# A change to a kernel

A Trainium2 kernel in raw Bass. Each change is traced through the code before it is run; then its result is given, and at the end why.

## The inputs

From the reference program:

~~~python
D_MODEL = 2048
BATCH = 1
SEQ = 512
DEPTH = 1
MIX_W = D_MODEL
POOL_W = MIX_W // 4
POOL_WINDOWS = (2, 4, 8, 16)
POOL_GROUP = POOL_W // len(POOL_WINDOWS)
GLA_W = MIX_W // 4
GLA_HEADS = 4
GLA_DV = GLA_W // GLA_HEADS
GLA_DK = GLA_DV // 2
GLA_RANK = 16
GLA_GATE_NORM = 16.0
GLA_CHUNK = 64
NSA_W = MIX_W // 2
NSA_HEAD_DIM = 64
NSA_HEADS = NSA_W // NSA_HEAD_DIM
NSA_GROUPS = 4
NSA_KV_W = NSA_GROUPS * NSA_HEAD_DIM
CMP_BLOCK = 32
CMP_STRIDE = 16
CMP_HIDDEN = 256
SLC_BLOCK = 64
N_SELECT = 16
WINDOW = 512
NSA_QBLOCK = 32
FORCE_BONUS = 100.0
FFN_HIDDEN = -(-8 * D_MODEL // (3 * 256)) * 256
EPS = 1e-6
IN_SIZES = (
    POOL_W,
    GLA_HEADS * GLA_DK,
    GLA_HEADS * GLA_DK,
    GLA_W,
    GLA_W,
    GLA_RANK,
    NSA_W,
    NSA_KV_W, NSA_KV_W,
    NSA_KV_W, NSA_KV_W,
    NSA_KV_W, NSA_KV_W,
    NSA_HEADS * 3,
)
IN_W = sum(IN_SIZES)
kernel_name = 'hybrid_pool_gla_nsa_block'
_drawn_inputs = setup_inputs
def setup_inputs(seed: int = 0) -> dict:
    key = jax.random.key(seed)
    ks = jax.random.split(key, 20)
    f32 = jnp.float32
    nrm = lambda k, shape, scale: jax.random.normal(k, shape, f32) * scale
    L, D = DEPTH, D_MODEL
    return {
        'x': nrm(ks[0], (BATCH, SEQ, D), 1.0),
        'c': nrm(ks[1], (BATCH, D), 1.0),
        'norm_mix_gain': 1.0 + nrm(ks[2], (L, D), 0.05),
        'norm_ffn_gain': 1.0 + nrm(ks[3], (L, D), 0.05),
        'w_mod': nrm(ks[4], (L, D, 6 * D), 0.5 * D ** -0.5),
        'b_mod': nrm(ks[5], (L, 6 * D), 0.02),
        'w_in': nrm(ks[6], (L, D, IN_W), D ** -0.5),
        'w_out': nrm(ks[7], (L, MIX_W, D), MIX_W ** -0.5),
        'pool_w': nrm(ks[8], (L, len(POOL_WINDOWS), POOL_GROUP, POOL_GROUP), POOL_GROUP ** -0.5),
        'pool_scale': 1.0 + nrm(ks[9], (L, POOL_W), 0.1),
        'gla_w_gk_up': nrm(ks[10], (L, GLA_RANK, GLA_HEADS * GLA_DK), GLA_RANK ** -0.5),
        'gla_b_gk': nrm(ks[11], (L, GLA_HEADS * GLA_DK), 0.02),
        'gla_norm_gain': 1.0 + nrm(ks[12], (L, GLA_DV), 0.05),
        'nsa_q_gain': 1.0 + nrm(ks[13], (L, NSA_HEAD_DIM), 0.05),
        'nsa_k_gain': 1.0 + nrm(ks[14], (L, 3, NSA_HEAD_DIM), 0.05),
        'nsa_cmp_pos': nrm(ks[15], (L, 2, CMP_BLOCK, NSA_HEAD_DIM), 0.02),
        'nsa_cmp_w1': nrm(ks[16], (L, 2, CMP_BLOCK * NSA_HEAD_DIM, CMP_HIDDEN), (CMP_BLOCK * NSA_HEAD_DIM) ** -0.5),
        'nsa_cmp_w2': nrm(ks[17], (L, 2, CMP_HIDDEN, NSA_HEAD_DIM), CMP_HIDDEN ** -0.5),
        'w_ffn_in': nrm(ks[18], (L, D, 2 * FFN_HIDDEN), D ** -0.5),
        'w_ffn_out': nrm(ks[19], (L, FFN_HIDDEN, D), FFN_HIDDEN ** -0.5),
    }
def setup_inputs(seed=0):
    import zlib
    import numpy as np
    out = dict(_drawn_inputs(seed))
    spreads = {}
    factors = {'norm_mix_gain': 4.135,
     'norm_ffn_gain': 3.877,
     'pool_scale': 4.072,
     'gla_w_gk_up': 3.573,
     'gla_b_gk': 38.889,
     'gla_norm_gain': 8.0,
     'nsa_q_gain': 8.0,
     'nsa_k_gain': 8.0,
     'nsa_cmp_pos': 34.26}
    for name, (base, spread) in spreads.items():
        noise = np.random.default_rng([zlib.crc32(name.encode()), seed]).standard_normal(out[name].shape)
        drawn = base * np.exp(spread * noise) if base else spread * noise
        out[name] = jnp.asarray(drawn.astype(out[name].dtype))
    for name, factor in factors.items():
        out[name] = (out[name] * factor).astype(out[name].dtype)
    return out
~~~

## The kernel

This version passes the check below. Parts that the changes do not touch are left out, as marked.

~~~python
from contextlib import ExitStack
import numpy as np
import concourse.bass as bass
from concourse import mybir
P = 128
D = 2048
S = 512
T = S // P
KD = D // P
U = 512
FFN = -(-8 * D // (3 * 256)) * 256
FG = FFN // (4 * P)
H, G, DH = 16, 4, 64
R = H // G
NCMP = 32
CST = 16
LH = 4
LEVELS = (64, 32, 16, 8, 4, 2, 1)
# ... lines 19 to 32 stand in the diff
ACT = mybir.ActivationFunctionType
AX = mybir.AxisListType
class Chain:
    def __init__(self, eng, sem):
        self.eng, self.sem, self.n, self.off = eng, sem, 0, 0
    def __call__(self, ins):
        self.n += 1
        ins.then_inc(self.sem, 1)
        self.eng.wait_ge(self.sem, self.off + self.n)
    def enter(self, i, per):
        self.start, self.per, self.off = self.n, per, i * per
    def leave(self, count):
        assert self.n - self.start == self.per, (self.n - self.start, self.per)
        self.n, self.off = self.start + count * self.per, 0
def layer_kernel(nc, xt, wstream, mstream, vecs, rows, tabs, cmp_tab, up, pool_w, w1, w2, out):
    with ExitStack() as ctx:
        def sem(name):
            return ctx.enter_context(nc.semaphore(name))
        place = [16512]
        def at(name, shape, dt=F32, offset=None):
            size = int(np.prod(shape[1:])) * 4
            if offset is None:
                offset = place[0]
                place[0] += -(-size // 32) * 32
            assert offset + size <= 229344, name
            return nc.alloc_sbuf_tensor_at(name, shape, dt, offset=offset)
        raw = at("raw", [P, RAW, U])
        whi = at("whi", [P, SPLIT, U], F32R)
        wlo = at("wlo", [P, SPLIT, U], F32R)
        ident = at("ident", [P, P])
        ones = at("ones", [P, P])
        vec = at("vec", [P, V_END])
        cact = at("cact", [P, KD])
        modc = at("modc", [P, 96])
        acol = at("acol", [P, KD])
        ss = at("ss", [P, 16])
        rstd = at("rstd", [P, 16])
        pbase = place[0]
        KB = 1024
        xs_base = pbase + 56 * KB
# ... lines 73 to 82 left out
        xs = at("xs", [P, 2, G, 544], F32, xs_base)
# ... lines 84 to 97 left out
        hmH = at("hmH", [P, KD, S], F32R, abase)
        hmL = at("hmL", [P, KD, S], F32R, abase + KD * S * 4)
        xT = at("xT", [P, KD, S], F32, pbase)
        xsq = at("xsq", [P, 2, S], F32, pbase + KD * S * 4)
# ... lines 102 to 108 stand in the diff
        qd[1], kd[1] = at("qd1", [P, 2, S]), at("kd1", [P, 2, S])
        gsq = at("gsq", [P, T, S], F32, pbase + 32 * KB)
        poolD = at("poolD", [P, 4, S], F32, pbase + 24 * KB)
        place[0] = pbase + 40 * KB
# ... lines 113 to 153 left out
        huL = at("huL", [P, 4, S], F32R, pbase + 4 * (KD * S + 4 * S))
        x1sq = at("x1sq", [P, 2, S], F32, tab_base)
        fvar = at("fvar", [P, S], F32, tab_base + 4 * 2 * S)
        gsil = at("gsil", [P, 2, S], F32, tab_base + 4 * 3 * S)
        hfull = at("hfull", [P, 2, S], F32, tab_base + 4 * 5 * S)
# ... lines 159 to 164 stand in the diff
        x_landed, small_landed = [sem(f"x_landed{i}") for i in range(4)], sem("small_landed")
        act_own, dve_own = sem("act_own"), sem("dve_own")
        sq_ready, sq_summed, var_ready, std_ready = sem("sq_ready"), sem("sq_summed"), sem("var_ready"), sem("std_ready")
        xn_ready = sem("xn_ready")
        cact_ready = sem("cact_ready")
        mod_used, mod_summed, hm_ready = sem("mod_used"), sem("mod_summed"), sem("hm_ready")
        mod_pe, mod_read, hm_full, hm_hi = (sem(n) for n in ("mod_pe", "mod_read", "hm_full", "hm_hi"))
        gla_const, nsa_const, dist_landed = sem("gla_const"), sem("nsa_const"), sem("dist_landed")
        w1_landed, w2_landed = sem("w1_landed"), sem("w2_landed")
# ... lines 174 to 179 left out
        xs_shift, bd_zeroed, c_saved, c_gt, c_hid, c_hsaved, c_out, c_dve, c_act = (
            sem(n) for n in ("xs_shift", "bd_zeroed", "c_saved", "c_gt", "c_hid", "c_hsaved", "c_out", "c_dve", "c_act"))
        qk_var, qk_std, qk_norm = (sem(n) for n in ("qk_var", "qk_std", "qk_norm"))
        n_qk, n_tr, n_trs = sem("n_qk"), sem("n_tr"), sem("n_trs")
        s_psum, s_saved, p_ready, pt_psum, pt_saved, pv_done = (sem(n) for n in (
            "s_psum", "s_saved", "p_ready", "pt_psum", "pt_saved", "pv_done"))
        cs_psum, cs_ready, cp_ready, cpt_psum, cpt_saved, cpv_done, o_saved = (sem(n) for n in (
            "cs_psum", "cs_ready", "cp_ready", "cpt_psum", "cpt_saved", "cpv_done", "o_saved"))
        m_psum, m_hi, m_lo, mixed = sem("m_psum"), sem("m_hi"), sem("m_lo"), sem("mixed")
        x1_landed, x1_ready, x1_sq, x1_summed, u_ready, f_var, f_std, f_v, f_hi, f_ready = (sem(n) for n in (
            "x1_landed", "x1_ready", "x1_sq", "x1_summed", "u_ready", "f_var", "f_std", "f_v", "f_hi", "f_ready"))
        gate_done, gate_saved, up_saved, h_hi, h_lo, y_done, y_added = (sem(n) for n in (
# ... lines 192 to 198 stand in the diff
                if wait:
                    sp.wait_ge(unit_ready, 2 * j - 6)
                sp.dma_start(raw[:, 2 * slot:2 * slot + 2, :].rearrange("p a b -> p (a b)"),
                             wstream[bass.ds(j * P, P), :]).then_inc(raw_landed[slot], 16)
            def load_mod(m, slot, wait=True, shared=False):
                if wait:
                    sp.wait_ge(mod_used, m - 3)
                    if shared:
                        sp.wait_ge(mod_pe, m - 3)
                sp.dma_start(modw[:, slot, :], mstream[bass.ds(m * P, P), :]).then_inc(mod_landed[slot], 16)
            sp.dma_start(vec[:, :], vecs).then_inc(small_landed, 16)
            sp.dma_start(ident[:, :], tabs[:, 0:P]).then_inc(small_landed, 16)
            sp.dma_start(ones[:, :], tabs[:, P:2 * P]).then_inc(small_landed, 16)
# ... lines 212 to 227 stand in the diff
            with sp.Fori(0, 4) as i:
                for s in range(4):
                    load_units(4 * i + 58 + s, (s + 2) % 4)
                    load_mod(8 * i + 64 + 2 * s, 2 * s % 4)
# ... lines 232 to 258 left out
        def _(pool):
            def low_parts(first, stop):
                with pool.Fori(first, stop) as i:
                    for r in range(8):
                        s = r % SPLIT
                        pool.wait_ge(unit_hi, 8 * i + r + 1)
                        nc.gpsimd.tensor_tensor(wlo[:, s, :], raw[:, r, :], whi[:, s, :].bitcast(F32),
                                                ALU.subtract).then_inc(unit_ready, 1)
            TT = nc.gpsimd.tensor_tensor
            def low_part(u):
# ... lines 269 to 275 stand in the diff
                q_gain = row[:, R_QG:R_QG + DH].unsqueeze(1).to_broadcast([P, T * R, DH])
                TT(qn[:, :, :].rearrange("p t (r d) -> p (t r) d", d=DH),
                   q_tok[:, bass.ds(g, 1), :, :].rearrange("p g t (r d) -> p (g t r) d", d=DH), q_gain, ALU.mult)
# ... lines 279 to 296 left out
        def used(u):
            return u + SPLIT
        @block.tensor
        def _(pe):
            def passes(acc, xa, xb, wa, wb, x_stationary, first, last):
                for n, (xo, wo) in enumerate(((xa, wa), (xb, wa), (xa, wb))):
                    lhs, rhs = (xo, wo) if x_stationary else (wo, xo)
                    ins = nc.tensor.matmul(acc, lhs, rhs, start=first and n == 0, stop=last and n == 2)
                return ins
            def token_block(u0, xH, xL, nk, bank, free, after, shifted):
                for k in range(nk):
                    s = k % SPLIT
                    pe.wait_ge(unit_ready, u0 + (k + 1))
                    for t in range(T):
# ... lines 311 to 317 stand in the diff
                        if t == T - 1:
                            ins.then_inc(unit_used, 1)
# ... lines 320 to 357 stand in the diff
                                 stop=k == KD - 1).then_inc(sq_summed, 1)
            def square_pair(d):
                sum_squares(2 * d)
                sum_squares(2 * d + 1)
# ... lines 362 to 369 stand in the diff
                for j in range(4):
# ... lines 371 to 390 stand in the diff
                ins.then_inc(pe_gla, 1)
# ... lines 392 to 475 left out
            def beside(n):
                if n == 0:
                    gate_inputs()
                elif n < 5:
                    level_part(0, n - 1)
                elif 10 <= n < 38:
                    level_part(1 + (n - 10) // 4, (n - 10) % 4)
                elif n == 39:
                    decayed_keys()
                elif 40 <= n < 44:
                    linear_attention(n - 40)
                elif 48 <= n < 52:
                    pool_windows(n - 48)
                elif 52 <= n < 56:
                    pool_mix(n - 52)
                elif 66 <= n < 74:
                    compress(0, 2 * (n - 66))
                elif n == 75:
                    pe.wait_ge(c_hsaved, 1)
                    pe.wait_ge(w2_landed, 16)
                    for m in range(2):
                        ins = nc.tensor.matmul(ps[:, 6, 0:DH], hid[:, m, :], w2s[:, 0, m, :], start=m == 0, stop=m == 1)
                    ins.then_inc(c_out, 1)
                elif n == 78:
                    pe.wait_ge(c_dve, 1)
                    nc.tensor.transpose(ps[:, 7, 0:P], kcn[:, :, :].rearrange("p a b -> p (a b)"),
                                        ident[:, :]).then_inc(c_out, 1)
                elif 79 <= n < 87:
                    compress(1, 2 * (n - 79))
                elif 88 <= n < 92:
                    g = n - 88
                    pe.wait_ge(c_act, g + 1)
                    pe.wait_ge(c_dve, 2)
                    for m in range(2):
                        ins = nc.tensor.matmul(ps[:, 6 + g % 2, 0:DH], hrep[:, m, :], w2s[:, 1, m, :],
                                               start=m == 0, stop=m == 1)
                    ins.then_inc(c_out, 1)
                elif n in (100, 106, 112, 118):
                    if n == 100:
# ... lines 515 to 526 stand in the diff
            NU = len(units)
            with pe.Fori(0, G) as g:
# ... lines 529 to 673 left out
        def _(act):
            A = nc.scalar.activation
            def split(rounds, first, stop):
                for k in range(first, stop):
                    if k % 2 == 0:
                        act.wait_ge(raw_landed[k % 8 // 2], 16 * rounds + 16 * (k // 8 + 1))
                    act.wait_ge(unit_used, 8 * rounds + (k + 1))
                    A(whi[:, k % SPLIT, :], raw[:, k % 8, :], ACT.Copy).then_inc(unit_hi, 1)
            act.wait_ge(small_landed, 48)
            A(cact[:, :], vec[:, V_C:V_C + KD], ACT.Silu).then_inc(cact_ready, 1)
            for k in range(KD):
# ... lines 685 to 687 left out
                    act.wait_ge(sq_summed, k - 1)
# ... lines 689 to 733 stand in the diff
                    ins = A(q_tok[:, 2 * (i - 6):2 * (i - 5), t, :], ps[:, t, :].rearrange("p (g d) -> p g d", g=2),
                            ACT.Copy)
                ins.then_inc(proj_saved, 1)
# ... lines 737 to 745 left out
            def beside(n):
# ... lines 747 to 776 left out
                elif n == 46:
                    act.wait_ge(var_ready, 2)
                    A(rstd[:, :], ss[:, :], ACT.Sqrt).then_inc(std_ready, 1)
                elif 48 <= n < 52:
# ... lines 781 to 786 stand in the diff
                    act.wait_ge(pool_pe, 5 + g)
                    A(poolT[:, g, :], ps[:, 4 + g, :], ACT.Copy,
                      scale=vec[:, V_PSC + g:V_PSC + g + 1]).then_inc(pool_act, 1)
# ... lines 790 to 815 left out
                elif n == 102:
                    act.wait_ge(qk_var, 1)
                    A(rk[:, :, :], rk[:, :, :], ACT.Sqrt).then_inc(qk_std, 1)
                elif n == 120:
# ... lines 820 to 834 stand in the diff
            act.wait_ge(qk_var, 3)
            A(rq[:, 1, :], rq[:, 1, :], ACT.Sqrt).then_inc(qk_std, 1)
            units = [(t, r, b) for t in range(T) for r in range(R) for b in range(2)]
            with act.Fori(0, G) as g:
                act.wait_ge(kz_zeroed, 1)
                for a in range(2):
                    half = slice(a * 64, (a + 1) * 64)
# ... lines 842 to 845 left out
                for b in range(2):
                    act.wait_ge(n_tr, 4 * g + b + 3)
                    for a in range(2):
                        half = slice(a * 64, (a + 1) * 64)
# ... lines 850 to 879 left out
            for k in range(KD):
                if k < 4:
                    src = poolT[:, k, :]
                else:
                    act.wait_ge(m_psum, k - 3)
                    src = ps[:, 4 + k % 4, :]
# ... lines 886 to 950 left out
        def _(dve):
            own = Chain(dve, dve_own)
            V = nc.vector
            V.memset(rstd[:, :], 0.0).then_inc(unit_used, SPLIT)
            V.memset(macc[:, :], 0.0).then_inc(mod_read, 1)
            dve.wait_ge(mod_read, 1)
# ... lines 957 to 963 stand in the diff
                ins = V.scalar_tensor_tensor(out=macc[:, :], in0=src, scalar=scal, in1=macc[:, :],
                                             op0=ALU.mult, op1=ALU.add)
                if e == 0:
                    own(ins)
                else:
                    ins.then_inc(mod_used, 1)
                    dve.wait_ge(mod_used, 8 * q + (d + 1))
            def add_mod(q):
# ... lines 972 to 1025 stand in the diff
                                vec[:, bass.ds(V_B + 32 + 4 * (q - 8), 4)], ALU.add).then_inc(mod_read, 1)
                dve.wait_ge(mod_read, q + 2)
# ... lines 1028 to 1076 left out
            def copies(l):
                for t in range(T):
                    dve.wait_ge(lev_att, 4 * l + t + 1)
                    mask = gmask[:, l:l + 1, :].bitcast(U32).to_broadcast([P, LH, P])
                    src = ps[:, 4 + t, :].rearrange("p (h i) -> p h i", h=LH)
# ... lines 1082 to 1126 left out
            dve.wait_ge(std_ready, 2)
            own(V.reciprocal(rstd[:, :], rstd[:, :]))
            dve.wait_ge(o_copied, T)
            for t in range(T):
                o = v_tok[:, t, :].rearrange("p (h d) -> p h d", h=LH)
                own(V.tensor_tensor(o, o, rstd[:, 4 * t:4 * t + 4].unsqueeze(2).to_broadcast([P, LH, P]), ALU.mult))
                own(V.tensor_tensor(o, o, row[:, R_GLA:R_GLA + P].unsqueeze(1).to_broadcast([P, LH, P]), ALU.mult))
                dve.wait_ge(g_silu, t + 1)
# ... lines 1135 to 1144 stand in the diff
            dve.wait_ge(dve_gla, 6)
            for v in range(2):
                if v:
                    dve.wait_ge(c_hid, 1)
                for i in range(16):
                    src = xs[:, v, :, 2 * i:2 * i + 512].rearrange("p g (n s) -> p g n s", s=CST)[:, :, :, 0]
                    V.tensor_scalar(gt[:, i, :].rearrange("p (g n) -> p g n", g=G), src,
                                    vec[:, V_POS + 16 * v + i:V_POS + 16 * v + i + 1], None, ALU.add).then_inc(c_gt, 1)
# ... lines 1153 to 1340 left out
def shape_tables():
# ... lines 1342 to 1344 left out
    for w in POOL_WINDOWS:
        inside = (s_ <= t_) & (s_ > t_ - w)
        own = (s_ == t_).astype(np.float32)
# ... lines 1348 to 1359 left out
    cmp_tab = bias.reshape(T, P, H * NCMP).transpose(1, 0, 2).reshape(P, T * H * NCMP)
    return tabs, slopes, np.ascontiguousarray(cmp_tab)
def lay_out(a):
    w_in, w_out, w_f, w_y = a["w_in"][0], a["w_out"][0], a["w_ffn_in"][0], a["w_ffn_out"][0]
# ... lines 1364 to 1377 stand in the diff
    gate = [column_tile(w_f, c) for c in range(4 * FG)]
    up = [column_tile(w_f, 4 * FG + c) for c in range(4 * FG)]
    def down(g):
        return np.concatenate([column_tile(w_y[4 * P * g:4 * P * (g + 1)], d) for d in range(KD)])
# ... lines 1382 to 1388 left out
    parts.append(down(FG - 1))
# ... lines 1390 to 1404 stand in the diff
        "xt": a["x"][0].T.reshape(KD, P, S).transpose(1, 0, 2).reshape(P, KD * S), "wstream": stream, "mstream": mstream, "vecs": vecs, "rows": rows,
        "tabs": tabs, "cmp_tab": cmp_tab,
        "up": a["gla_w_gk_up"][0], "pool_w": a["pool_w"][0].transpose(1, 0, 2).reshape(P, 4 * P),
        "w1": a["nsa_cmp_w1"][0].reshape(2, KD, P, 2 * P).transpose(0, 2, 1, 3).reshape(2, P, KD * 2 * P),
# ... lines 1409 to 1421 left out
~~~

## The check

Each version is built for the chip and then run in the instruction-level simulator with its race detector on. The run must end, and the outputs must be finite and agree with the reference within bounds. A version can fail by a data race, a semaphore race, a deadlock, NaN or inf, wrong values, a read of memory that it has not written, or a refusal by the build. The simulator fills memory that was never written with NaN and refuses most reads of bytes that still belong to an earlier tile. The race detector takes semaphore waits and drains, with what follows from them, as order. Queue order serves between TensorE's matmuls and transposes, except in the row-tile case below; on another engine it does not order a compute instruction's write after an earlier compute instruction's read, whatever the distance. It also counts as data races, when nothing orders them, two engines on one PSUM bank and 32-partition quadrant, reads included; two matmuls from different row tiles of one tiling mode into one bank and quadrant; and two Pool instructions in which different Q7 cores both read or both write the same 16 partitions, the cores being counted from each operand's start partition. A wait on an engine's compute instruction covers its earlier compute instructions. Most reads of SBUF or PSUM bytes last written under another tensor's name are refused, padding included.

## Change 1, to the kernel above

~~~diff
--- before.py
+++ after.py
@@ -19,14 +19,14 @@
 POOL_WINDOWS = (2, 4, 8, 16)
 EPS = 1e-6
 FAR = 1e30
-UNITS_IN = 16 + 4 + 8 * KD
+UNITS_IN = 28 + 7 * KD + 8
 UNITS_OUT = 4 * KD
 UNITS_FFN = 2 * KD + 16
 UNITS = UNITS_IN + UNITS_OUT + FG * UNITS_FFN
 RAW = 8
 SPLIT = 4
 V_C, V_GMIX, V_GFFN, V_B, V_GKB, V_PSC, V_SLOPE, V_POS, V_END = 0, 16, 32, 48, 144, 146, 150, 166, 198
-M_SHA, M_SCA, M_GA, M_SCF, M_SHF, M_GF = 0, 16, 32, 48, 64, 80
+M_GA, M_SCF, M_SHF, M_GF = 32, 48, 64, 80
 R_QG, R_KG, R_GLA, R_END = 0, 64, 256, 384
 F32, F32R, U32 = mybir.dt.float32, mybir.dt.float32r, mybir.dt.uint32
 ALU = mybir.AluOpType
@@ -102,7 +102,10 @@
         xvar = at("xvar", [P, S], F32, pbase + (KD + 2) * S * 4)
         xrstd = at("xrstd", [P, S], F32, pbase + (KD + 3) * S * 4)
         modw = at("modw", [P, 4, 2 * U], F32, qk_base)
+        modx = at("modx", [P, 4, 2 * U], F32, xs_base)
         macc = at("macc", [P, U], F32, lg_base)
+        pacc = [at(f"pacc{i}", [P, U], F32, pbase + (40 + 2 * i) * KB) for i in range(2)]
+        pacc2 = [at(f"pacc2{i}", [P, U // 2], F32, pbase + (44 + i) * KB) for i in range(2)]
         place[0] = pbase + 24 * KB
         qd, kd = [None, None], [None, None]
         qd[0], kd[0] = at("qd0", [P, 2, S]), at("kd0", [P, 2, S])
@@ -159,6 +162,8 @@
         ps = ctx.enter_context(nc.psum_tensor("ps", [P, 8, U], F32))
         raw_landed = [sem(f"raw_landed{i}") for i in range(4)]
         mod_landed = [sem(f"mod_landed{i}") for i in range(4)]
+        pre_landed = [sem(f"pre_landed{i}") for i in range(8)]
+        mod_scaled, mod_pool, mod_sums, kc_saved = (sem(n) for n in ("mod_scaled", "mod_pool", "mod_sums", "kc_saved"))
         unit_hi, unit_ready, unit_used = sem("unit_hi"), sem("unit_ready"), sem("unit_used")
         dve_steps = sem("dve_steps")
         tile_done, proj_saved = sem("tile_done"), sem("proj_saved")
@@ -192,7 +197,16 @@
             "gate_done", "gate_saved", "up_saved", "h_hi", "h_lo", "y_done", "y_added"))
         stored, kz_zeroed = sem("stored"), sem("kz_zeroed")
         block = ctx.enter_context(nc.Block())
-        U_LG, U_N, U_OUT, U_FFN = 16, 20, UNITS_IN, UNITS_IN + UNITS_OUT
+        U_N, U_OUT, U_FFN = 28, UNITS_IN, UNITS_IN + UNITS_OUT
+        def block_units(i):
+            return 8 if i == 3 else KD
+        def block_start(i):
+            return U_N + KD * i - (8 if i > 3 else 0)
+        def tiles_before(i):
+            return 4 + 3 * i - (2 if i > 3 else 0)
+        UNIT_STEPS = (4, 6, 7, 9, 10, 12, 13)
+        def pre_tile(m):
+            return modw[:, m % 8, :] if m % 8 < 4 else modx[:, m % 8 - 4, :]
         @block.sync
         def _(sp):
             def load_units(j, slot, wait=True):
@@ -212,16 +226,25 @@
             for n in range(4):
                 sp.dma_start(xT[:, 4 * n:4 * n + 4, :].rearrange("p a b -> p (a b)"),
                              xt[:, 4 * n * S:(4 * n + 4) * S]).then_inc(x_landed[n], 16)
-            for m in range(4):
-                load_mod(m, m, wait=False)
+            def load_pre(m):
+                if m >= 8:
+                    sp.wait_ge(mod_used, m - 7)
+                    sp.wait_ge(mod_pe, m - 7)
+                    sp.wait_ge(mod_pool, m - 7)
+                sp.dma_start(pre_tile(m), mstream[m * P:(m + 1) * P, :]).then_inc(pre_landed[m % 8], 16)
+            for m in range(8):
+                load_pre(m)
             for j in range(4):
                 load_units(j, j, wait=False)
-            with sp.Fori(1, 16) as i:
+            for m in range(8, 64):
+                load_pre(m)
+                if m in (20, 24, 34, 38, 41, 44, 47, 50, 53, 57, 61):
+                    j = 4 + (20, 24, 34, 38, 41, 44, 47, 50, 53, 57, 61).index(m)
+                    load_units(j, j % 4)
+            load_units(15, 3)
+            with sp.Fori(0, 10) as i:
                 for s in range(4):
-                    load_mod(4 * i + s, s, shared=True)
-            with sp.Fori(0, 13) as i:
-                for s in range(4):
-                    load_units(4 * i + 4 + s, s)
+                    load_units(4 * i + 16 + s, s)
             load_units(56, 0)
             load_units(57, 1)
             sp.wait_ge(c_hid, 2)
@@ -269,7 +292,27 @@
                 pool.wait_ge(unit_hi, u + 1)
                 TT(wlo[:, u % SPLIT, :], raw[:, u % 8, :], whi[:, u % SPLIT, :].bitcast(F32),
                    ALU.subtract).then_inc(unit_ready, 1)
-            low_parts(0, U_OUT // 8)
+            def add_scaled(m):
+                q, d = m // 8, m % 8
+                if d == 0 and q >= 2:
+                    pool.wait_ge(mod_sums, q - 1)
+                pool.wait_ge(mod_scaled, m + 1)
+                src = pre_tile(m)[:, U // 2:U]
+                if d == 0:
+                    ins = nc.gpsimd.tensor_copy(pacc2[q % 2][:, :], src)
+                else:
+                    pool.wait_ge(mod_pool, m)
+                    ins = TT(pacc2[q % 2][:, :], pacc2[q % 2][:, :], src, ALU.add)
+                ins.then_inc(mod_pool, 1)
+            for u in range(4):
+                low_part(u)
+            for m in range(64):
+                add_scaled(m)
+                if m >= 16 and (m % 16) in UNIT_STEPS:
+                    low_part(4 + 7 * (m // 16 - 1) + UNIT_STEPS.index(m % 16))
+            for u in range(25, 32):
+                low_part(u)
+            low_parts(4, U_OUT // 8)
             for u in range(U_OUT // 8 * 8, U_OUT):
                 low_part(u)
             def gains(g):
@@ -311,7 +354,7 @@
                         if k == 0:
                             pe.wait_ge(*free(t))
                             if shifted:
-                                pe.wait_ge(xs_shift, t + 1)
+                                pe.wait_ge(xs_shift, 3 + min(t, 1))
                         tok = slice(t * P, (t + 1) * P)
                         ins = passes(ps[:, bank + t, :], xH[:, k, tok], xL[:, k, tok], whi[:, s, :], wlo[:, s, :],
                                      True, k == 0, k == nk - 1)
@@ -320,38 +363,46 @@
                         elif k == nk - 1:
                             ins.then_inc(tile_done, 1)
                     after(k)
-            def column_block(u0, xH, xL, free, x_ready, bank, after=None):
-                for k in range(KD):
-                    s = k % SPLIT
-                    pe.wait_ge(unit_ready, u0 + (k + 1))
-                    pe.wait_ge(*x_ready(k))
-                    for c in range(4):
-                        if k == 0:
-                            pe.wait_ge(*free(c))
-                        col = slice(c * P, (c + 1) * P)
-                        ins = passes(ps[:, bank + c, :], xH[:, k, :], xL[:, k, :], whi[:, s, col], wlo[:, s, col],
-                                     False, k == 0, k == KD - 1)
-                        if c == 3:
-                            ins.then_inc(unit_used, 1)
-                        elif k == KD - 1:
-                            ins.then_inc(tile_done, 1)
-                    if after is not None:
-                        after(k)
+            def value_block(u0, after):
+                for j in range(8):
+                    s = j % SPLIT
+                    pe.wait_ge(unit_ready, u0 + (j + 1))
+                    for kk in range(2):
+                        k = 2 * j + kk
+                        for c in range(2):
+                            if k == 0:
+                                pe.wait_ge(proj_saved, 12 + c + 1)
+                            col = slice((2 * kk + c) * P, (2 * kk + c + 1) * P)
+                            ins = passes(ps[:, c, :], hmH[:, k, :], hmL[:, k, :], whi[:, s, col], wlo[:, s, col],
+                                         False, k == 0, k == KD - 1)
+                            if k == KD - 1 and c == 0:
+                                ins.then_inc(tile_done, 1)
+                    ins.then_inc(unit_used, 1)
+                    after(2 * j)
+                    after(2 * j + 1)
             def modulate(q, beside=None):
-                pe.wait_ge(mod_read, q + 1)
+                acc = ps[:, 7, 4 * (q % 2):4 * (q % 2) + 4]
+                if q:
+                    pe.wait_ge(mod_read, q + 1)
                 for d in range(8):
-                    pe.wait_ge(mod_landed[d % 4], 32 * q + 16 * (d // 4 + 1))
+                    m = 8 * q + d
+                    pe.wait_ge(pre_landed[m % 8], 16 * (m // 8 + 1))
                     for j in range(2):
-                        ins = nc.tensor.matmul(ps[:, 4 + j, 0:1], modw[:, d % 4, j * P:(j + 1) * P],
-                                               cact[:, 2 * d:2 * d + 1], start=d == 0, stop=False)
+                        ins = nc.tensor.matmul(acc[:, j:j + 1], pre_tile(m)[:, j * P:(j + 1) * P],
+                                               cact[:, 2 * d:2 * d + 1], start=d == 0 and j == 0, stop=False,
+                                               skip_group_check=True)
                     ins.then_inc(mod_pe, 1)
                     if beside is not None:
                         beside(d)
                 pe.wait_ge(mod_used, 8 * q + 8)
                 for j in range(4):
-                    ins = nc.tensor.matmul(ps[:, 4 + j, 0:1], macc[:, j * P:(j + 1) * P], ones[:, 0:1],
-                                           start=j >= 2, stop=True)
-                ins.then_inc(mod_summed, 1)
+                    nc.tensor.matmul(acc[:, j:j + 1], pacc[q % 2][:, j * P:(j + 1) * P], ones[:, 0:1], start=False,
+                                     stop=j < 2, skip_group_check=True)
+                pe.wait_ge(mod_pool, 8 * q + 8)
+                for j in range(2):
+                    ins = nc.tensor.matmul(acc[:, 2 + j:3 + j], pacc2[q % 2][:, j * P:(j + 1) * P], ones[:, 0:1],
+                                           start=False, stop=True, skip_group_check=True)
+                ins.then_inc(mod_sums, 1)
             def sum_squares(k):
                 pe.wait_ge(sq_ready, k + 1)
                 nc.tensor.matmul(ps[:, 0, :], ones[:, :], xsq[:, k % 2, :], start=k == 0,
@@ -362,8 +413,44 @@
             pe.wait_ge(small_landed, 48)
             pe.wait_ge(cact_ready, 1)
             modulate(0, square_pair)
-            with pe.Fori(1, 8) as i:
-                modulate(i)
+            def first_unit(u):
+                kq, i, s = u // 7, u % 7, u % SPLIT
+                pe.wait_ge(unit_ready, u + 1)
+                if u == 0:
+                    pe.wait_ge(var_ready, 1)
+                if i < 4:
+                    k = 4 * kq + i
+                    pe.wait_ge(hm_ready, k + 1)
+                    for c in range(4):
+                        col = slice(c * P, (c + 1) * P)
+                        ins = passes(ps[:, c, :], hmH[:, k, :], hmL[:, k, :], whi[:, s, col], wlo[:, s, col],
+                                     False, k == 0, k == KD - 1)
+                        if k == KD - 1 and c < 3:
+                            ins.then_inc(tile_done, 1)
+                elif i == 4:
+                    for k in range(4 * kq, 4 * kq + 4):
+                        col = slice((k % 4) * 64, (k % 4) * 64 + 64)
+                        ins = passes(ps[0:64, 4, :], hmH[:, k, :], hmL[:, k, :], whi[:, s, col], wlo[:, s, col],
+                                     False, k == 0, k == KD - 1)
+                else:
+                    for kk in range(2):
+                        k = 4 * kq + 2 * (i - 5) + kk
+                        for c in range(2):
+                            col = slice((2 * kk + c) * P, (2 * kk + c + 1) * P)
+                            ins = passes(ps[:, 5 + c, :], hmH[:, k, :], hmL[:, k, :], whi[:, s, col], wlo[:, s, col],
+                                         False, k == 0, k == KD - 1)
+                            if k == KD - 1 and c == 0:
+                                ins.then_inc(tile_done, 1)
+                ins.then_inc(unit_used, 1)
+            modulate(1)
+            for kq in range(1, 4):
+                for half in range(2):
+                    def at_step(d):
+                        if 8 * half + d in UNIT_STEPS:
+                            first_unit(7 * (kq - 1) + UNIT_STEPS.index(8 * half + d))
+                    modulate(2 * kq + half, at_step)
+            for u in range(21, 28):
+                first_unit(u)
             def sum_columns(q, bank):
                 pe.wait_ge(mod_used, 8 * q + 8)
                 pe.wait_ge(mod_read, q + 1)
@@ -371,20 +458,13 @@
                     ins = nc.tensor.matmul(ps[:, bank, j:j + 1], macc[:, j * P:(j + 1) * P], ones[:, 0:1],
                                            start=True, stop=True)
                 ins.then_inc(mod_summed, 1)
-            pe.wait_ge(mod_read, 9)
-            column_block(0, hmH, hmL, lambda c: (var_ready, 1), lambda k: (hm_ready, k + 1), 0)
-            for k in range(KD):
-                if k % 4 == 0:
-                    pe.wait_ge(unit_ready, U_LG + k // 4 + 1)
-                col = slice((k % 4) * 64, (k % 4) * 64 + 64)
-                ins = passes(ps[0:64, 4, :], hmH[:, k, :], hmL[:, k, :], whi[:, k // 4, col], wlo[:, k // 4, col],
-                             False, k == 0, k == KD - 1)
-                if k % 4 == 3:
-                    ins.then_inc(unit_used, 1)
             def gate_inputs():
                 pe.wait_ge(gla_const, 16 * 5)
                 pe.wait_ge(act_gla, 1)
                 pe.wait_ge(proj_saved, 4)
+                pe.wait_ge(kc_saved, 2)
+                pe.wait_ge(xs_shift, 2)
+                pe.wait_ge(mod_read, 9)
                 for f in range(2):
                     ins = nc.tensor.matmul(ps[:, 4 + f, :], upw[0:16, f * P:(f + 1) * P], lgT[0:16, :], start=True,
                                            stop=True)
@@ -515,12 +595,10 @@
                         pe.wait_ge(c_saved, 1)
                     sum_columns(8 + (n - 100) // 6, 7)
             for i in range(8):
-                u0 = U_N + KD * i
                 if i == 3:
-                    column_block(u0, hmH, hmL, lambda c: (proj_saved, 4 * i + c + 1), lambda k: (hm_ready, KD), 0,
-                                 after=lambda k: beside(KD * i + k))
+                    value_block(block_start(3), lambda k: beside(KD * 3 + k))
                 else:
-                    token_block(u0, hmH, hmL, KD, 0, lambda t: (proj_saved, 4 * i + t + 1),
+                    token_block(block_start(i), hmH, hmL, KD, 0, lambda t: (proj_saved, 20 if i == 4 and t else 4 * i + t + 1),
                                 after=lambda k: beside(KD * i + k), shifted=i == 4)
             pe.wait_ge(c_saved, 1)
             units = [(t, r, b) for t in range(T) for r in range(R) for b in range(2)]
@@ -689,45 +767,65 @@
                 A(xsq[:, k % 2, :], xT[:, k, :], ACT.Square).then_inc(sq_ready, 1)
             act.wait_ge(var_ready, 1)
             A(xrstd[:, :], xvar[:, :], ACT.Sqrt).then_inc(std_ready, 1)
+            def scale_rows(m):
+                act.wait_ge(pre_landed[m % 8], 16 * (m // 8 + 1))
+                part = pre_tile(m)[:, U // 2:U]
+                A(part, part, ACT.Copy, scale=cact[:, 2 * (m % 8):2 * (m % 8) + 1]).then_inc(mod_scaled, 1)
+            def hm_high(k):
+                act.wait_ge(hm_full, k + 1)
+                A(hmH[:, k, :], xT[:, k, :], ACT.Copy).then_inc(hm_hi, 1)
+            act.wait_ge(cact_ready, 1)
+            split(0, 0, 4)
+            for m in range(64):
+                scale_rows(m)
+                if m >= 16 and 2 <= m % 16 < 6:
+                    hm_high(4 * (m // 16 - 1) + m % 16 - 2)
+                if m >= 16 and (m % 16) in UNIT_STEPS:
+                    u = 4 + 7 * (m // 16 - 1) + UNIT_STEPS.index(m % 16)
+                    split(0, u, u + 1)
+            for k in range(12, 16):
+                hm_high(k)
             for dst, src in ((ptab[:, :, :].rearrange("p a b -> p (a b)"), tabs[:, 2 * P:14 * P]),
                              (gmask[:, :, :].rearrange("p a b -> p (a b)"), tabs[:, 14 * P:22 * P]),
                              (row[:, :], rows.partition_broadcast(P)),
                              (poolw[:, :], pool_w), (upw[0:16, :], up)):
                 act.dma_start(dst, src).then_inc(gla_const, 16)
-            split(0, 0, 4)
-            for k in range(KD):
-                act.wait_ge(hm_full, k + 1)
-                A(hmH[:, k, :], xT[:, k, :], ACT.Copy).then_inc(hm_hi, 1)
-                if k >= 4:
-                    split(0, k, k + 1)
-            act.wait_ge(hm_ready, KD)
-            split(0, 16, 19)
+            split(0, 25, 29)
             for c in range(4):
                 if c < 3:
                     act.wait_ge(tile_done, c + 1)
                 else:
-                    act.wait_ge(unit_used, used(16))
+                    act.wait_ge(unit_used, used(25))
                 A(qkT[:, c, :], ps[:, c, :], ACT.Copy, scale=DH ** -0.5 if c < 2 else 1.0).then_inc(proj_saved, 1)
-                if c == 2:
-                    split(0, 19, 20)
-            split(0, 20, 24)
-            act.wait_ge(unit_used, used(20))
+            split(0, 29, 30)
+            act.wait_ge(unit_used, used(26))
             A(lgT[0:64, :], ps[0:64, 4, :], ACT.Copy).then_inc(act_gla, 1)
+            split(0, 30, 31)
+            for c in range(2):
+                if c == 0:
+                    act.wait_ge(tile_done, 4)
+                else:
+                    act.wait_ge(unit_used, used(28))
+                for a in range(2):
+                    ins = A(xs[0:64, 0, 2 * c + a, 0:S], ps[a * 64:(a + 1) * 64, 5 + c, :], ACT.Copy)
+                ins.then_inc(kc_saved, 1)
+            split(0, 31, 32)
             def high(u):
                 if u % 2 == 0:
                     act.wait_ge(raw_landed[u % 8 // 2], 16 * (u // 8 + 1))
                 act.wait_ge(unit_used, u + 1)
                 A(whi[:, u % SPLIT, :], raw[:, u % 8, :], ACT.Copy).then_inc(unit_hi, 1)
             def save_tile(i, t):
-                if t < 3:
-                    act.wait_ge(tile_done, 3 * i + 3 + t + 1)
+                if t < (1 if i == 3 else 3):
+                    act.wait_ge(tile_done, tiles_before(i) + t + 1)
                 else:
-                    act.wait_ge(unit_used, used(U_N + KD * (i + 1)))
+                    act.wait_ge(unit_used, used(block_start(i + 1)))
                 if i == 3:
                     for a in range(2):
-                        g = 2 * (t % 2) + a
-                        ins = A(xs[0:64, t // 2, g, 0:S], ps[a * 64:(a + 1) * 64, t, :], ACT.Copy)
-                elif i < 6:
+                        ins = A(xs[0:64, 1, 2 * t + a, 0:S], ps[a * 64:(a + 1) * 64, t, :], ACT.Copy)
+                    ins.then_inc(proj_saved, 2)
+                    return
+                if i < 6:
                     dst = (u_tok, v_tok, g_tok, None, kv_tok[0], kv_tok[1])[i]
                     ins = A(dst[:, t, :], ps[:, t, :], ACT.Copy)
                 else:
@@ -781,6 +879,7 @@
                     g = n - 48
                     act.wait_ge(pool_pe, g + 1)
                     A(poolD[:, g, :], ps[:, 4 + g, :], ACT.Copy).then_inc(pool_act, 1)
+                    act.wait_ge(proj_saved, 13 + g)
                     A(g_tok[:, g, :], g_tok[:, g, :], ACT.Silu).then_inc(g_silu, 1)
                 elif 52 <= n < 56:
                     g = n - 52
@@ -820,15 +919,20 @@
                     act.wait_ge(qk_var, 2)
                     A(rq[:, 0, :], rq[:, 0, :], ACT.Sqrt).then_inc(qk_std, 1)
             for i in range(8):
-                for k in range(KD):
-                    u = U_N + KD * i + k
-                    if k == KD - 1:
-                        for t in range(3):
+                last = block_units(i) - 1
+                for k in range(last + 1):
+                    u = block_start(i) + k
+                    if k == last:
+                        for t in range(1 if i == 3 else 3):
                             save_tile(i, t)
                     high(u + 4)
-                    if k == KD - 1:
-                        save_tile(i, 3)
-                    beside(KD * i + k)
+                    if k == last:
+                        save_tile(i, 1 if i == 3 else 3)
+                    if i == 3:
+                        beside(KD * i + 2 * k)
+                        beside(KD * i + 2 * k + 1)
+                    else:
+                        beside(KD * i + k)
             o = 2 * P
             act.dma_start(dist[:, :], tabs[:, o + 20 * P:o + 24 * P]).then_inc(dist_landed, 16)
             act.dma_start(cmpb[:, :, :].rearrange("p a b -> p (a b)"), cmp_tab).then_inc(nsa_const, 16)
@@ -957,7 +1061,7 @@
             def mod_step(q, d, e):
                 src, scal = modw[:, d % 4, e * U:(e + 1) * U], cact[:, 2 * d + e:2 * d + e + 1]
                 if e == 0:
-                    dve.wait_ge(mod_landed[d % 4], 32 * q + 16 * (d // 4 + 1))
+                    dve.wait_ge(mod_landed[d % 4], 32 * (q - 8) + 16 * (d // 4 + 1))
                 if d == 0 and e == 0:
                     own(V.tensor_scalar(macc[:, :], src, scal, None, ALU.mult))
                     return
@@ -972,54 +1076,65 @@
                 for d in range(8):
                     mod_step(q, d, 0)
                     mod_step(q, d, 1)
-            def half_mod(i):
+            def pre_mod(q, inside=None):
+                acc = pacc[q % 2]
+                if q >= 2:
+                    dve.wait_ge(mod_sums, q - 1)
                 for d in range(8):
-                    dve.wait_ge(mod_landed[d % 4], 32 * i + 16 * (d // 4 + 1))
-                    src, scal = modw[:, d % 4, U:2 * U], cact[:, 2 * d + 1:2 * d + 2]
+                    m = 8 * q + d
+                    dve.wait_ge(pre_landed[m % 8], 16 * (m // 8 + 1))
+                    src, scal = pre_tile(m)[:, U:2 * U], cact[:, 2 * d + 1:2 * d + 2]
                     if d == 0:
-                        own(V.tensor_scalar(macc[:, :], src, scal, None, ALU.mult))
+                        ins = V.tensor_scalar(acc[:, :], src, scal, None, ALU.mult)
                     else:
-                        own(V.scalar_tensor_tensor(out=macc[:, :], in0=src, scalar=scal, in1=macc[:, :],
-                                                   op0=ALU.mult, op1=ALU.add))
-                    V.scalar_tensor_tensor(out=macc[:, U // 2:U], in0=modw[:, d % 4, U // 2:U],
-                                           scalar=cact[:, 2 * d:2 * d + 1], in1=macc[:, U // 2:U],
-                                           op0=ALU.mult, op1=ALU.add).then_inc(mod_used, 1)
-                    dve.wait_ge(mod_used, 8 * i + (d + 1))
-                dve.wait_ge(mod_summed, i + 1)
-                V.tensor_tensor(modc[:, bass.ds(4 * i, 4)], ps[:, 4:8, 0], vec[:, bass.ds(V_B + 4 * i, 4)],
-                                ALU.add).then_inc(mod_read, 1)
+                        ins = V.scalar_tensor_tensor(out=acc[:, :], in0=src, scalar=scal, in1=acc[:, :],
+                                                     op0=ALU.mult, op1=ALU.add)
+                    ins.then_inc(mod_used, 1)
+                    dve.wait_ge(mod_used, m + 1)
+                    if d == 1 and inside is not None:
+                        inside()
+            def pre_columns(q):
+                dve.wait_ge(mod_sums, q + 1)
+                V.tensor_tensor(modc[:, 4 * q:4 * q + 4], ps[:, 7, 4 * (q % 2):4 * (q % 2) + 4],
+                                vec[:, V_B + 4 * q:V_B + 4 * q + 4], ALU.add).then_inc(mod_read, 1)
+                dve.wait_ge(mod_read, q + 2)
+            def modulate_rows(kq):
+                own(V.scalar_tensor_tensor(out=acol[:, 4 * kq:4 * kq + 4], in0=modc[:, 8 * kq + 4:8 * kq + 8], scalar=1.0,
+                                           in1=vec[:, V_GMIX + 4 * kq:V_GMIX + 4 * kq + 4], op0=ALU.add, op1=ALU.mult))
+                dve.wait_ge(xn_ready, 4 * kq + 4)
+                for k in range(4 * kq, 4 * kq + 6):
+                    if k < 4 * kq + 4:
+                        V.tensor_scalar(xT[:, k, :], xT[:, k, :], acol[:, k:k + 1], modc[:, 8 * kq + k % 4:8 * kq + k % 4 + 1],
+                                        ALU.mult, ALU.add).then_inc(hm_full, 1)
+                    if k >= 4 * kq + 2:
+                        dve.wait_ge(hm_hi, k - 1)
+                        V.tensor_tensor(hmL[:, k - 2, :], xT[:, k - 2, :], hmH[:, k - 2, :].bitcast(F32),
+                                        ALU.subtract).then_inc(hm_ready, 1)
+            def normalise_rows(kq):
+                dve.wait_ge(std_ready, 1)
+                for k in range(4 * kq, 4 * kq + 4):
+                    V.tensor_tensor(xT[:, k, :], xT[:, k, :], xrstd[:, :], ALU.mult).then_inc(xn_ready, 1)
             dve.wait_ge(cact_ready, 1)
-            with dve.Fori(0, 2) as i:
-                own.enter(i, 8)
-                half_mod(i)
-            own.leave(2)
+            pre_mod(0)
             dve.wait_ge(sq_summed, KD)
             own(V.tensor_scalar(xvar[:, :], ps[:, 0, :], 1.0 / D, EPS, ALU.mult, ALU.add))
             V.reciprocal(xvar[:, :], xvar[:, :]).then_inc(var_ready, 1)
-            with dve.Fori(0, 4) as i:
-                own.enter(i, 8)
-                half_mod(i + 2)
-                dve.wait_ge(std_ready, 1)
-                for k in range(4):
-                    x_k = xT[:, bass.ds(4 * i + k, 1), :].rearrange("p a b -> p (a b)")
-                    V.tensor_tensor(x_k, x_k, xrstd[:, :], ALU.mult).then_inc(xn_ready, 1)
-            own.leave(4)
-            with dve.Fori(0, 2) as i:
-                own.enter(i, 8)
-                half_mod(i + 6)
-            own.leave(2)
-            dve.wait_ge(mod_read, 9)
-            own(V.scalar_tensor_tensor(out=acol[:, :], in0=modc[:, 16:32], scalar=1.0, in1=vec[:, V_GMIX:V_GMIX + 16],
-                                       op0=ALU.add, op1=ALU.mult))
-            dve.wait_ge(xn_ready, KD)
-            for k in range(KD + 1):
-                if k < KD:
-                    V.tensor_scalar(xT[:, k, :], xT[:, k, :], acol[:, k:k + 1], modc[:, k:k + 1],
-                                    ALU.mult, ALU.add).then_inc(hm_full, 1)
-                if k:
-                    dve.wait_ge(hm_hi, k)
-                    V.tensor_tensor(hmL[:, k - 1, :], xT[:, k - 1, :], hmH[:, k - 1, :].bitcast(F32),
-                                    ALU.subtract).then_inc(hm_ready, 1)
+            pre_mod(1, lambda: pre_columns(0))
+            normalise_rows(0)
+            for kq in range(1, 4):
+                def last_rows():
+                    pre_columns(2 * kq - 1)
+                    modulate_rows(kq - 1)
+                pre_mod(2 * kq, last_rows)
+                normalise_rows(kq)
+                pre_mod(2 * kq + 1, lambda: pre_columns(2 * kq))
+            pre_columns(7)
+            modulate_rows(3)
+            for c in range(2):
+                dve.wait_ge(kc_saved, c + 1)
+                for a in range(2):
+                    ins = V.tensor_copy(xs[64:128, 0, 2 * c + a, 0:S - 1], ps[a * 64:(a + 1) * 64, 5 + c, 1:S])
+                ins.then_inc(xs_shift, 1)
             def finish_mod(q, bank):
                 dve.wait_ge(mod_summed, q + 1)
                 V.tensor_tensor(modc[:, bass.ds(32 + 4 * (q - 8), 4)], ps[:, bank, 0:4],
@@ -1135,10 +1250,10 @@
                 V.tensor_tensor(v_tok[:, t, :], v_tok[:, t, :], g_tok[:, t, :], ALU.mult).then_inc(dve_gla, 1)
             dve.wait_ge(pool_act, 8)
             V.memset(bd[:, :, :], 0.0).then_inc(bd_zeroed, 1)
-            for c in range(4):
-                dve.wait_ge(proj_saved, 17 + c)
+            for c in range(2):
+                dve.wait_ge(proj_saved, 18 + 2 * c)
                 for a in range(2):
-                    ins = V.tensor_copy(xs[64:128, c // 2, 2 * (c % 2) + a, 0:S - 1], ps[a * 64:(a + 1) * 64, c, 1:S])
+                    ins = V.tensor_copy(xs[64:128, 1, 2 * c + a, 0:S - 1], ps[a * 64:(a + 1) * 64, c, 1:S])
                 ins.then_inc(xs_shift, 1)
             dve.wait_ge(xs_shift, 4)
             dve.wait_ge(proj_saved, 20)
@@ -1364,14 +1479,20 @@
     units = np.zeros((UNITS, P, U), np.float32)
     def k_tiles(w):
         return w.reshape(-1, P, w.shape[1])
-    units[0:16] = k_tiles(w_in[:, 512:1024])
+    qk, kc, vc = (k_tiles(w_in[:, c:c + n]) for c, n in ((512, U), (3088, 256), (3344, 256)))
     narrow = k_tiles(np.concatenate([w_in[:, 2048:2064], w_in[:, 4624:4672]], axis=1))
-    for k in range(KD):
-        units[16 + k // 4, :, (k % 4) * 64:(k % 4) * 64 + 64] = narrow[k]
-    n = 20
-    for c in (0, 1024, 1536, 3088, 3600, 4112, 2064, 2576):
-        units[n:n + KD] = k_tiles(w_in[:, c:c + U])
-        n += KD
+    def pairs(tiles):
+        return tiles.reshape(-1, 2, P, U // 2).transpose(0, 2, 1, 3).reshape(-1, P, U)
+    for kq in range(4):
+        units[7 * kq:7 * kq + 4] = qk[4 * kq:4 * kq + 4]
+        for k in range(4):
+            units[7 * kq + 4, :, k * 64:(k + 1) * 64] = narrow[4 * kq + k]
+        units[7 * kq + 5:7 * kq + 7] = pairs(kc[4 * kq:4 * kq + 4])
+    n = 28
+    for c in (0, 1024, 1536, None, 3600, 4112, 2064, 2576):
+        part = pairs(vc) if c is None else k_tiles(w_in[:, c:c + U])
+        units[n:n + len(part)] = part
+        n += len(part)
     def column_tile(w, c):
         tile = w[:, c * P:(c + 1) * P]
         return tile.reshape(-1, 4, P, P).transpose(0, 2, 1, 3).reshape(-1, P, U)
@@ -1390,15 +1511,18 @@
     units[n:] = np.concatenate(parts)
     stream = units.reshape(UNITS // 2, 2, P, U).transpose(0, 2, 1, 3).reshape(UNITS // 2 * P, 2 * U)
     order = (0, 1, 2, 4, 3, 5)
-    w_mod = a["w_mod"][0].reshape(8, 2, P, 6, 4, U)[:, :, :, order]
-    mstream = w_mod.transpose(3, 4, 0, 2, 1, 5).reshape(24 * 8 * P, 2 * U)
-    b_mod = a["b_mod"][0].reshape(6, D)
+    def quarters(m):
+        m = m[list(order)].reshape(24, *m.shape[2:])
+        return np.concatenate([m[[0, 4, 1, 5, 2, 6, 3, 7]], m[8:]])
+    w_mod = a["w_mod"][0].reshape(8, 2, P, 6, 4, U).transpose(3, 4, 0, 2, 1, 5)
+    mstream = quarters(w_mod).reshape(24 * 8 * P, 2 * U)
+    b_mod = quarters(a["b_mod"][0].reshape(6, 4, U)).reshape(24 * U)
     def cols(v):
         return v.reshape(-1, P).T
     tabs, slopes, cmp_tab = shape_tables()
     pos = a["nsa_cmp_pos"][0].reshape(2, 16, P).transpose(2, 0, 1).reshape(P, 32)
     vecs = np.concatenate([cols(a["c"][0]), cols(a["norm_mix_gain"][0]), cols(a["norm_ffn_gain"][0]),
-                           *[cols(b_mod[i]) for i in order], cols(a["gla_b_gk"][0]),
+                           cols(b_mod), cols(a["gla_b_gk"][0]),
                            cols(a["pool_scale"][0]), np.broadcast_to(slopes, (P, H)), pos], axis=1)
     rows = np.concatenate([a["nsa_q_gain"][0], a["nsa_k_gain"][0].reshape(-1), a["gla_norm_gain"][0]])
     return {
~~~

### Trace

1. The diff, hunk by hunk.
 - Constants: UNITS_IN becomes 28 + 7·16 + 8 = 148, equal to the old 16 + 4 + 128. `M_SHA` and `M_SCA` go.
 - SBUF: `modx` at xs_base (16 KB), `pacc` at pbase+40K and +42K, `pacc2` at +44K and +45K.
 - Semaphores: `pre_landed[8]`, `mod_scaled`, `mod_pool`, `mod_sums`, `kc_saved`.
 - Helpers: `block_units`, `block_start`, `tiles_before`, `UNIT_STEPS`, `pre_tile`.
 - SP: 64 modulation tiles over eight slots, unit loads interleaved.
 - Pool: `add_scaled`, then `low_part` interleaved.
 - PE: the `xs_shift` threshold changes, `value_block` replaces `column_block`, `modulate` moves to bank 7, `first_unit` is added, `gate_inputs` gains waits, and block 3 is rerouted.
 - ACT: `scale_rows`, `hm_high`, later constant DMAs, k-compress saves, new `save_tile` thresholds, a `proj_saved` wait before Silu, new block loops.
 - DVE: the `mod_landed` base in `mod_step`, `pre_mod`, `pre_columns`, `modulate_rows`, early `xs` shifts.
 - Host: `units` and `mstream` reordered.

2. PSUM bank 7 in `modulate`. Does one start flag suffice for four columns? The d=0, j=0 matmul has start and clears the bits of the whole bank, as the Trainium skill states in its PSUM page. Column 1 then overwrites, as do columns 2 and 3 at their first `pacc` matmul. The `pacc2` matmuls add onto columns 2 and 3. The halves add up: odd rows sit in `pacc`, even rows' first 256 columns go direct, the last 256 through ACT and Pool. For q=1, PE waits `mod_read` 2, which is the initial memset plus `pre_columns(0)`, so the DVE read of bank 7 precedes it. At the end `gate_inputs` waits `mod_read` 9 = 1 + 8.

3. Tile slots. Can DMA overwrite a tile in use? `load_pre(m)` waits `mod_used`, `mod_pe` and `mod_pool` at m-7. For m=8 that is 1 on each, so tile 0 is read by DVE, PE and Pool; the ACT in-place scale precedes the Pool read through `mod_scaled`. For m=63 the count is 56, tile 55. That closes it.

4. Accumulator reuse. `pre_mod(2)` waits `mod_sums` 1, and Pool at q=2, d=0 waits the same. PE raises it after the last `pacc2` matmul, which covers its earlier `pacc` reads.

5. Early progress. Does the unit pipeline jam? At m=20 ACT runs `split(0,4,5)`, which needs `unit_used` 5 (4 from the memset plus unit 0).
 - PE reaches unit 0 at d=4 of `modulate(2)` and needs `hm_ready` 1.
 - DVE gives that inside `pre_mod(2)` after `hm_hi` 1, raised by ACT at m=18.
 - `hm_high(2)` at m=20 needs `hm_full` 3, issued before DVE waits `hm_hi` 1.
 - SP after tile 20 waits `unit_ready` 2, already met by units 0–3.
 - Middle: j=9 after m=44 waits 12, unit 11, which Pool does at m=36.
 - Last: j=14 after m=61 waits 22, unit 21, at m=57; j=15 waits 24, unit 23, at m=60.
 No cycle here.

6. Saves after the first block. `qkT` c=3 waits `unit_used` 29, units 0–24; unit 24 is the last of the qk units. `lgT` waits 30. Bank 5 waits `tile_done` 4, bank 6 waits 32. DVE shifts follow `kc_saved`, so ACT and DVE do not share a bank. `gate_inputs` waits `kc_saved` 2 and `xs_shift` 2 before banks 4 and 5 are rewritten.

7. Block 3 counts. `proj_saved` is 16 before it, then 18 and 20. Block 4 waits 17 for t=0, met only at 18, and 20 otherwise; `xs_shift` 3 and 4 match the DVE's later two increments. `block_start(4)` = 84 and `tiles_before(4)` = 14 = 4 + 9 + 1 agree with PE.

8. SBUF overlap. The constant DMAs are issued after `hm_high(15)`, which follows `pre_columns(7)` and so `mod_sums` 8; `pacc` is dead by then. `xs` is first written after `modulate(7)`, so `modx` is dead. The layout lines 73–97 and 113–153 are left out, so other overlaps cannot be settled.

9. Renamed semaphore. Who still waits on `mod_summed`? Old `modulate` ended with `ins.then_inc(mod_summed, 1)`, run for q = 0..7, giving 8. New `modulate` ends with `ins.then_inc(mod_sums, 1)`. The remaining printed incrementer is `sum_columns`, which ends in `ins.then_inc(mod_summed, 1)` and is first called with q=8 at n=100: `sum_columns(8 + (n - 100) // 6, 7)`.
 The consumer is unchanged: `def finish_mod(q, bank): dve.wait_ge(mod_summed, q + 1)`. Its column index `32 + 4 * (q - 8)` shows that q starts at 8, so the first wait is for 9.

10. Test by count. Before the change: 8 from `modulate` plus 1 from `sum_columns(8)` gives 9. After: 0 + 1 = 1. Could later `sum_columns` calls raise it to 9? `sum_columns(9)` at n=106 first does `pe.wait_ge(mod_read, q + 1)`, that is 10. `mod_read` stands at 9 after the eight `pre_columns`; the tenth increment comes from `finish_mod(8)`, which is stuck at `mod_summed` 9. PE waits for DVE and DVE for PE. `mod_step` was rebased by 8 for `mod_landed`, but no such shift appears here. An omitted line raising `mod_summed` by 8 would have broken the old count of exactly q + 1, since a wait at 9 would then pass before the sums.

11. Weighing. The riskiest new data accesses (bank 7, slot reuse, in-place scaling) are closed by waits. The mismatch of step 9 holds on every schedule: DVE should stop in `finish_mod(8)` with `mod_summed` at 1, and PE at `sum_columns(9)`. The forecast is a hang.

Verdict before the run: it deadlocks (chance of passing: 4 in 100).

### Result

The version deadlocked.

~~~text
DeadlockException: Deadlock detected!
simulate(): machine quiescent with 9 timeline(s) still parked — deadlock:
  Core 0: PE waits for DVE, DVE waits for PE.
  The program has branches, so an instruction said to be still to come may never run.
  Core 0: PE is stuck at I-3932 (EventSemaphore, just before kernel.py:458): mod_used (Sem139) is 72 and must be >= 80. DVE I-9745 (TensorScalarPtr, kernel.py:1068) would add 1, but comes 10 instructions after I-9727, where DVE is stuck; 95 more instructions would add to it.
  Core 0: DVE is stuck at I-9727 (TensorTensor, kernel.py:1140): mod_summed (Sem140) is 1 and must be >= 9. PE I-3936 (Matmult, kernel.py:458) would add 1, but comes 4 instructions after I-3932, where PE is stuck; 11 more instructions would add to it.
  Core 0: PL is stuck at I-1406 (TensorTensor, kernel.py:288): unit_hi (Sem120) is 127 and must be >= 128. ACT I-7995 (Activation, kernel.py:817) would add 1, but comes 1 instruction after I-7993, where ACT is stuck; 180 more instructions would add to it.
  Core 0: SP is stuck at I-11314 (FusedRegOps, just before kernel.py:222): mod_used (Sem139) is 72 and must be >= 73. DVE I-9745 (TensorScalarPtr, kernel.py:1068) would add 1, but comes 10 instructions after I-9727, where DVE is stuck; 95 more instructions would add to it.
  Core 0: ACT is stuck at I
~~~

## Trying a fix

Steps 9 and 10 found this fault. The message's DVE line has `mod_summed` at 1 against 9, in `finish_mod`; PE's line has `mod_used` at 72 against 80, in `sum_columns(9)`. A repair can count from q = 8, as `mod_landed` already does. The ACT line is cut.

~~~diff
--- before.py
+++ after.py
@@ -1137,5 +1137,5 @@
                 ins.then_inc(xs_shift, 1)
             def finish_mod(q, bank):
-                dve.wait_ge(mod_summed, q + 1)
+                dve.wait_ge(mod_summed, q - 7)
                 V.tensor_tensor(modc[:, bass.ds(32 + 4 * (q - 8), 4)], ps[:, bank, 0:4],
                                 vec[:, bass.ds(V_B + 32 + 4 * (q - 8), 4)], ALU.add).then_inc(mod_read, 1)
~~~

Each `sum_columns(q, bank)` from q = 8 adds one, so `q - 7` is exactly its count: 1 for q = 8, 2 for q = 9. The wait still covers the matmuls that read `macc` and write the bank. `mod_used` and `mod_read` keep their totals of 64 and 9 before q = 8. The risk is another old threshold on `mod_summed` in a left-out line, or a later race that the hang hid. A pass is likely. Chance of passing: 86 in 100.

The patched version passed the check.

The pass confirms that `q - 7` matches what `sum_columns` supplies from q = 8 on, and that no second fault lay behind the hang; the patched version was not run on a chip. The patch cures the fault: the wait still stands before the read of the bank and now asks for exactly the increment of its own sums. It adds no order and gives up no part of the change. The printed lines show no other wait to mend.

## Why change 1 failed

The deciding rule is that a `wait_ge` never passes when the increments it still lacks lie behind a wait for increments that the engine it stops makes only later. It comes from the code and the message. Before the change, eight calls of the old `modulate` supplied eight of the nine increments that `q + 1` asked for at q = 8. A chip would hang too (not run): the Trainium skill's page on hangs names unsatisfiable semaphore waits as a cause.

The trace in hindsight. Step 9 decided it, with the count of 1 in step 10. One step is false: step 10 says `sum_columns(9)` "first does `pe.wait_ge(mod_read, q + 1)`". Its first line is `pe.wait_ge(mod_used, 8 * q + 8)`, and the message puts PE there. The cycle stands, since DVE raises `mod_used` further only after `finish_mod(8)`. The count of 10 for `mod_read` is right but is never reached.

Step 8 left open the overlaps that turn on left-out layout lines. The patched version keeps the same buffers, slots and banks, so its pass settles that doubt and those of steps 2 to 7 for the simulator only.

To carry over. When a change moves increments from one semaphore to a new one, list every remaining wait on the old one and recount its threshold, above all waits whose count, such as `q + 1` from q = 8, includes the moved increments.
